# A change to a kernel

A Trainium2 kernel in Tile. Each change is traced through the code before it is run; then its result is given, and at the end why.

## The inputs

From the reference program:

~~~python
D_MODEL = 1024
BATCH = 1
SEQ = 256
DEPTH = 2
HEAD_DIM = 64
DIL_GROUPS = ((128, 1), (512, 4), (2048, 16))
HEADS_PER_DIL_GROUP = 4
N_HEADS_A = HEADS_PER_DIL_GROUP * len(DIL_GROUPS)
N_HEADS_B = 6
N_HEADS_C = 6
N_HEADS = N_HEADS_A + N_HEADS_B + N_HEADS_C
MIX_WIDTH = N_HEADS * HEAD_DIM
WIDTH_A = HEADS_PER_DIL_GROUP * HEAD_DIM
WIDTH_B = N_HEADS_B * HEAD_DIM
WIDTH_C = N_HEADS_C * HEAD_DIM
ROPE_DIM = HEAD_DIM // 4
ROPE_THETA = 500000.0
MOBA_BLOCK = 256
MOBA_TOPK = 3
MOBA_QCHUNK = 32
SB_QBLOCK = 128
D_FF = 4 * D_MODEL
N_BRANCHES = 3
NORM_EPS = 1e-6
IN_COLS = 3 * MIX_WIDTH + N_BRANCHES * D_MODEL
GRID_W = 64
CTX_LEN = 256
MIX_WIDTH_2 = D_MODEL
GROUP_WIDTH = MIX_WIDTH_2 // 2
N_Q_HEADS = GROUP_WIDTH // HEAD_DIM
N_KV_HEADS = N_Q_HEADS // 4
KV_WIDTH = N_KV_HEADS * HEAD_DIM
HYENA_WIDTH = GROUP_WIDTH
HYENA_ORDER = 2
HYENA_SHORT_CONV = 3
HYENA_EMB = 33
HYENA_HIDDEN = 64
HYENA_DECAY_TARGET = 1e-2
HYENA_SHORT_DECAY_PCT = 0.3
Q_BLOCK = 128
def setup_inputs(seed=0):
    out = dict(first_inputs(seed))
    for name, value in second_inputs(seed + 1).items():
        if name != "x":
            out[name + "_2"] = value
    return out
def setup_inputs(seed=0):
    import zlib
    import numpy as np
    out = dict(_drawn_inputs(seed))
    spreads = {}
    factors = {'glob_q_norm_2': 8.0,
     'glob_k_norm_2': 8.0,
     'hy_conv_b_2': 2.932,
     'win_q_norm_2': 8.0,
     'win_k_norm_2': 8.0,
     'win_sink_2': 8.0,
     'nat_q_norm_2': 8.0,
     'nat_k_norm_2': 8.0,
     'nat_rpb_2': 36.111}
    for name, (base, spread) in spreads.items():
        noise = np.random.default_rng([zlib.crc32(name.encode()), seed]).standard_normal(out[name].shape)
        drawn = base * np.exp(spread * noise) if base else spread * noise
        out[name] = jnp.asarray(drawn.astype(out[name].dtype))
    for name, factor in factors.items():
        out[name] = (out[name] * factor).astype(out[name].dtype)
    return out
~~~

## The kernel

This version passes the check below. Parts that the changes do not touch are left out, as marked.

~~~python
import functools
import math
from contextlib import ExitStack
import numpy as np
import concourse.bass as bass
import concourse.tile as tile
from concourse import mybir
F32 = mybir.dt.float32
F32R = mybir.dt.float32r
AF = mybir.ActivationFunctionType
ALU = mybir.AluOpType
PSUM = bass.MemoryType.PSUM
P = 128
T = 256
D = 1024
NCH = D // P
EPS = 1e-6
NEG = -1e30
# ... lines 19 to 27 left out
def _consts1():
# ... lines 29 to 32 left out
    add = lambda m: np.where(m, 0.0, NEG).astype(np.float32)
# ... lines 34 to 38 left out
    rc, rs = _rope1()
    kk = np.arange(P)
    tri = -(kk[:, None] >= kk[None, :]).astype(np.float32)
    parts = {
# ... lines 43 to 60 left out
QK_ORDER = QK_A + QK_B + QK_C
GATE_ORDER = [b * 8 + 2 * i + j for i in range(4) for b in range(3) for j in range(2)]
HYPOS = 33
PERM = np.concatenate([np.arange(64) + 64 * h for p in range(4) for h in (p, p + 4)])
def _consts2():
    t = np.arange(T)
    row, col = (t // 64).astype(np.float32), (t % 64).astype(np.float32)
# ... lines 68 to 74 left out
    blk = np.zeros((P, P), np.float32)
    blk[:64, :64] = blk[64:, 64:] = 1.0 / 64
    q, k = np.arange(T)[:, None], np.arange(T)[None, :]
    band = np.where(np.abs(q - k) <= 128, 0.0, NEG).astype(np.float32)
    return {"blk": np.concatenate([blk, np.ones((P, P), np.float32)], 1), "rope2": np.concatenate([c, s], 1),
            "band": np.concatenate([band[:P], band[P:]], 1)}
def _hyena_consts():
# ... lines 82 to 96 left out
    sh = t + 0.5
# ... lines 98 to 110 left out
SHUF1 = [i ^ 1 for i in range(32)]
# ... lines 112 to 117 left out
def _layout(inputs):
    a = {k: np.asarray(v) for k, v in inputs.items()}
    out = {}
    fm = lambda x: x.T.reshape(NCH, P, -1).transpose(1, 0, 2)
    out["x"], out["ctx"] = fm(a["x"][0]), fm(a["ctx_2"][0])
    qk, vv, gt, oo, uu, dd = [], [], [], [], [], []
    for l in range(2):
        w = a["w_in"][l]
        cols = np.concatenate([np.arange(P) + (0 if t == "q" else 1536) + P * i for t, i in QK_ORDER])
        qk.append(_fm_tiles(w[:, cols]))
        vv.append(_tm_tiles(w[:, 3072:4608], 384))
        cols = np.concatenate([np.arange(P) + 4608 + P * i for i in GATE_ORDER])
# ... lines 130 to 136 left out
    col = lambda v: v.reshape(-1, P).T
# ... lines 138 to 140 left out
    at = lambda names, sizes: dict(zip(names, np.cumsum((0,) + sizes)))
    off = at(("aq", "ak", "av", "hu", "ag", "hg"), (512, 128, 128, 1536, 512, 512))
    r = lambda t, n, p=False: off[t] + (PERM if p else np.arange(n))
    cols = np.concatenate([r("hu", 1536), r("ak", 256), r("aq", 512, True), r("ag", 512, True), r("hg", 512)])
    out["w2e"] = _fm_tiles(w[0][:, cols])
    off = at(("wq", "wk", "wv", "nq", "nk", "nv", "wg", "ng"), (512, 128, 128, 512, 512, 512, 512, 512))
    cols = np.concatenate([r("wk", 256), r("nk", 512), r("wq", 512, True), r("nq", 512), r("wg", 512, True), r("ng", 512)])
    out["w2o"] = _fm_tiles(w[1][:, cols])
    out["w2v"] = _tm_tiles(w[1][:, r("nv", 512)], T, 4)
    rows = np.concatenate([PERM, np.arange(512) + 512])
    out["wo2"] = np.stack([_fm_tiles(a["w_out_2"][l][rows]) for l in range(2)])
# ... lines 152 to 174 left out
    bias = np.where(ok[None], a["nat_rpb_2"][0][:, ri, ci], np.float32(NEG))
# ... lines 176 to 178 left out
class _K:
    NU = {"u": 36, "v": 16}
    def __init__(self, tc, ctx, ins):
        self.tc, self.nc, self.ins = tc, tc.nc, ins
        pool = lambda n, **kw: ctx.enter_context(tc.tile_pool(name=n, bufs=1, **kw))
        self.res, self.wp, self.up, self.tp = pool("res"), pool("w"), pool("u"), pool("t")
        self.ps = pool("ps", space=PSUM)
        self.log_table, self.tanhs = None, []
        self.pending, self.rate = [], 1
        self.flows, self.tail = [], None
    def psum(self, tag="mm"):
        return self.ps.tile([P, 512], F32, name="ps_" + tag, tag=tag, bufs={"mm": 3, "s": 2, "n": 1, "t": 1, "o": 1}[tag])
    def u(self, name, dtype=F32, tag="u"):
        return self.up.tile([P, 512], dtype, name=name, tag=tag, bufs=self.NU[tag])
# ... lines 193 to 195 left out
    def t2(self, name, dtype=F32, tag="q"):
        return self.tp.tile([P, 512], dtype, name=name, tag="t2" + tag, bufs={"a": 8, "q": 4, "h": 4}[tag])
    def t1(self, name, cols=T, tag="q"):
        if cols != T:
            return self.tp.tile([P, cols], F32, name=name, tag=f"t{cols}", bufs=24)
        return self.tp.tile([P, T], F32, name=name, tag="t1" + tag, bufs={"a": 2, "q": 4}[tag])
    def tmp(self, name, cols):
        return self.t1(name) if cols == T else self.t2(name)
    def load(self, src, name="c", tag="u"):
        t = self.u(name, tag=tag)
        t = t[:src.shape[0], :src.shape[1]]
        self.nc.sync.dma_start(t, src)
        return t
# ... lines 209 to 213 left out
    def table(self, after=(), name="natural_log_exp_and_others"):
        return self.behind(self.nc.scalar.preload_act_table_set(name), after)
    def split(self, hi, lo, v):
        self.nc.scalar.copy(hi, v)
        self.nc.vector.tensor_sub(lo, v, hi)
    def raw(self, src, n=1024):
        t = self.wp.tile([P, 1024], F32, name="raw", tag="raw", bufs=5)
        self.nc.sync.dma_start(t[:, :n], src)
        return t[:, :n]
    def weights(self, src, n=1024):
        raw = self.raw(src, n)
        hi = self.wp.tile([P, 1024], F32R, name="hi", tag="hi", bufs=3)
        lo = self.wp.tile([P, 1024], F32R, name="lo", tag="lo", bufs=3)
        self.split(hi[:, :n], lo[:, :n], raw)
        for _ in range(self.rate):
            if self.pending:
                self.pending.pop(0)()
        return hi, lo
    def pause(self, n=1):
        while n and self.flows:
            if next(self.flows[0], self) is self:
                self.flows.pop(0)
            else:
                n -= 1
    def drain(self, n=100):
        for flow in self.flows[:n]:
            for _ in flow:
                pass
        self.flows = self.flows[n:]
    def settle(self):
        if self.tail:
            fn, self.tail = self.tail, None
            fn()
    def mm3(self, out, w, x, start, stop):
        mm = self.nc.tensor.matmul
        (wh, wl), (xh, xl) = w, x
        mm(out, wh, xh, start=start, stop=False)
        mm(out, wh, xl, start=False, stop=False)
        mm(out, wl, xh, start=False, stop=stop)
    def fm(self, *args):
        _run(self.fmg(*args))
    def fmg(self, out, w, at, acts, start=True, stop=True):
        hi, lo = w
        n = len(acts)
        for c in range(n):
            s = slice((at + c) * P, (at + c + 1) * P)
            self.mm3(out, (hi[:, s], lo[:, s]), acts[c], start and c == 0, stop and c == n - 1)
            if c % 4 == 3:
                yield
    def tm(self, srcs, n, h, emit):
        acc = [self.psum() for _ in range(2)]
        for c2, src in enumerate(srcs):
            hi, lo = self.weights(src, 2 * n)
            for t, p in enumerate(acc):
                s = slice(t * P, (t + 1) * P)
                for c in (2 * c2, 2 * c2 + 1):
                    cs = slice((c % 2) * n, (c % 2 + 1) * n)
                    xh, xl = h[c]
                    self.mm3(p[:, :n], (xh[:, s], xl[:, s]), (hi[:, cs], lo[:, cs]), c == 0, c == NCH - 1)
                yield
        for t, p in enumerate(acc):
            emit(t, p[:, :n])
    def rsqrt(self, r, v, t):
        nc = self.nc
        self.last_ln = nc.scalar.activation(r, v, AF.Ln, bias=self.eps[:v.shape[0]])
        if self.log_table:
            self.behind(self.last_ln, [self.log_table])
        nc.scalar.activation(r, r, AF.Exp, scale=-0.5)
        nc.vector.scalar_tensor_tensor(t, v, EPS, r, op0=ALU.add, op1=ALU.mult)
        nc.vector.scalar_tensor_tensor(t, t, -0.5, r, op0=ALU.mult, op1=ALU.mult)
        nc.vector.scalar_tensor_tensor(r, t, 1.5, r, op0=ALU.add, op1=ALU.mult)
    def acc(self):
        return _Squares(self)
    def rstd(self, acc):
        p = self.psum("n")
        acc.mean(p[:, :T])
        r = self.tp.tile([P, T], F32, name="rstd", tag="rstd", bufs=3)
        self.rsqrt(r, p[:, :T], self.t1("nt"))
        return r
    def sigmoids(self, pairs):
# ... lines 294 to 296 left out
        self.table(done)
    def exp(self, *args, **kw):
        self.last_exp = self.nc.scalar.activation(*args, **kw)
    def exp_rows(self, sb, mn, scale, src=None):
        ls = self.t1("ls", 1)
        self.exp(sb, sb if src is None else src, AF.Exp, scale=scale, bias=mn, accum_out=ls)
        return ls
class _Squares:
    def __init__(self, k):
        self.k, self.sum = k, k.tp.tile([P, T], F32, name="acc", tag="acc", bufs=2)
    def add(self, c, x, g=1.0):
# ... lines 308 to 311 left out
        sq = self.k.tp.tile([P, T], F32, name="sq", tag="sq", bufs=2)
        nc.scalar.activation(sq, x, AF.Square, scale=g)
        if c == NCH - 1:
            self.last = sq
        else:
            nc.gpsimd.tensor_add(self.sum, self.sum, sq)
    def mean(self, p):
        for i, a in enumerate((self.sum, self.last)):
            self.k.nc.tensor.matmul(p, self.k.mean, a, start=i == 0, stop=i == 1)
    def mean_tok(self, p, t):
        for i, a in enumerate((self.sum, self.last)):
            self.k.nc.tensor.matmul(p, a[:, t * P:(t + 1) * P], self.k.mean[:, :2], start=i == 0, stop=i == 1)
def _run(pieces):
    for _ in pieces:
        pass
def _flow(parts):
    tail = None
    for part in parts:
        while True:
            try:
                next(part)
            except StopIteration as e:
                if tail:
                    tail()
                tail = e.value
                break
            if tail:
                tail()
                tail = None
            yield
    if tail:
        tail()
def _bc(ap, n):
    return ap[:, None, :].to_broadcast([P, n, ap.shape[-1]])
def _v3(t):
    return t.rearrange("p (a b) -> p a b", b=T)
# ... lines 348 to 353 stand in the diff
    def gx(c, gi):
        g = g1[:, gi * 8 + c:gi * 8 + c + 1]
        hi, lo = k.pair("h")
        nc.scalar.activation(hi, x[c], AF.Copy, scale=g)
        nc.vector.scalar_tensor_tensor(lo, x[c], g, hi, op0=ALU.mult, op1=ALU.subtract)
        return hi, lo
    h = [gx(c, 2 * layers[0]) for c in range(NCH)]
    acc = None
    for l in layers:
        rstd = rtok = None
        qkt, vt, oT = {}, {}, []
        ct = [k.load(ins["c1"][:, 256 + 512 * i:768 + 512 * i], "c1") for i in range(5)]
        ropec, ropes = ct[0][:, :T], ct[0][:, T:]
        maska = (ct[1][:, :384], (ct[2], ct[3][:, :T]))
        maskb = (ct[1][:, 384:], (ct[3][:, T:],))
        maskc, tri = ct[4][:, :384], ct[4][:, 384:]
        def rstd_tok():
            p = k.psum("n")
            for t in range(2):
                acc.mean_tok(p[:, 2 * t:2 * t + 2], t)
            r = k.t1("rtok", 4)
            k.rsqrt(r, p[:, :4], k.t1("ntok", 4))
            return r
        def qk_block(b, rope):
            nonlocal rstd, rtok, acc
            p = k.psum()
            for f in range(2):
                yield from k.fmg(p[:, f * T:(f + 1) * T], first.pop() if first else k.weights(ins["wqk"][l, 2 * b + f]), 0, h)
            if acc is None:
                acc = k.acc()
                for c in range(NCH):
                    acc.add(c, x[c])
# ... lines 386 to 388 left out
            if rope:
                qs, sh = k.t2("qs"), k.t2("sh")
                nc.vector.tensor_tensor(_v3(qs), _v3(p), _bc(rstd, 2), op=ALU.mult)
                nc.vector.stream_shuffle(sh, qs, SHUF8)
                nc.vector.tensor_tensor(_v3(sh), _v3(sh), _bc(ropes, 2), op=ALU.mult)
                nc.vector.tensor_tensor(_v3(qs), _v3(qs), _bc(ropec, 2), op=ALU.mult)
                nc.vector.tensor_add(out, qs, sh)
            else:
                nc.vector.tensor_tensor(_v3(out), _v3(p), _bc(rstd, 2), op=ALU.mult)
            for f in range(2):
                qkt[QK_ORDER[2 * b + f]] = out[:, f * T:(f + 1) * T]
        def v_group(n):
# ... lines 401 to 404 left out
            yield from k.tm([ins["wv"][l, n, i] for i in range(4)], 384, h, emit)
        def pv(o, heads, pT, start, stop):
            for t in range(2):
                for half in range(2):
                    n, off = divmod(heads[half], 6)
                    out, p = (o[_half(half), P * t:T], pT[half][:, T * t:T * t + T - P * t])
                    nc.tensor.matmul(out, vt[n, t][:, off * 64:off * 64 + 64], p, start=start and t == 0, stop=stop and t == 1)
        def softmax_pair(hs, masks):
            ng = len(hs[0])
            prob = []
            for qt in range(2):
                nk = (qt + 1) * P
                sbs = [[k.t2("sb", tag="a")] + ([k.t1("sb", tag="a")] if ng * nk > 512 else []) for _ in range(2)]
                prev = [1e30, 1e30]
                per = 512 // nk
                for i, g in enumerate(range(0, ng, per)):
                    n = min(ng - g, per)
                    sp = [k.psum("s") for _ in range(2)]
                    for j in range(n):
                        for half in range(2):
                            hd, ps = hs[half][g + j], _half(half)
                            nc.tensor.matmul(sp[half][:, j * nk:(j + 1) * nk], qkt["q", hd // 2][ps, qt * P:(qt + 1) * P],
                                             qkt["k", hd // 2][ps, :nk], start=True, stop=True)
                    mask = masks[1][i] if qt else masks[0]
                    for half in range(2):
                        mn = k.t1("mn", 1)
                        nc.vector.tensor_tensor_reduce(out=sbs[half][i][:, :n * nk], in0=sp[half][:, :n * nk], in1=mask, scale=-0.125,
                                                       scalar=prev[half], op0=ALU.add, op1=ALU.min, accum_out=mn)
                        prev[half] = mn
                    if g + per < ng:
                        k.pause(PA[0])
                for half in range(2):
                    sb = [s[:, :min(512, ng * nk - 512 * i)] for i, s in enumerate(sbs[half])]
                    ls = [k.exp_rows(s, prev[half], -1.0) for s in sb]
                    if len(sb) > 1:
                        nc.vector.tensor_add(ls[0], ls[0], ls[1])
                    nc.vector.reciprocal(ls[0], ls[0])
                    for s in sb:
                        nc.vector.tensor_scalar(s, s, ls[0], None, op0=ALU.mult)
                    prob.append(sb)
                k.settle()
                k.pause(PA[1 + qt])
            o = k.psum("o")
            for g in range(ng):
                pT = []
                for half in range(2):
                    tp = k.psum("tn"[half])
                    p0, p1 = prob[half], prob[2 + half]
                    nc.tensor.transpose(tp[:, :P], p0[0][:, g * P:(g + 1) * P], k.ident)
# ... lines 454 to 460 left out
            def tail():
                pv(o, [hs[half][ng - 1] for half in range(2)], pT, ng == 1, True)
                output(o)
            k.tail = tail
        def stick_pair(hds):
# ... lines 466 to 491 left out
            def tail():
                o = k.psum("o")
                pv(o, hds, aa, True, True)
                output(o)
# ... lines 496 to 500 left out
        gates = {}
        def gate(b):
            p = k.psum()
            for f in range(2):
                yield from k.fmg(p[:, f * T:(f + 1) * T], k.weights(ins["wg"][l, 2 * b + f]), 0, h)
            gt = k.u("gt")
            nc.vector.tensor_tensor(_v3(gt), _v3(p), _bc(rstd, 2), op=ALU.mult)
            gates[b % 3, b // 3] = gt
        _run(_flow([qk_block(b, True) for b in range(6)] + [v_group(0), v_group(1)]))
        k.flows = [_flow([qk_block(b, True) for b in range(6, 9)] + [v_group(2)])]
        for p in range(2):
            softmax_pair([[g * 4 + 2 * p + half for g in range(3)] for half in range(2)], maska)
        k.drain()
        k.flows = [_flow([qk_block(b, False) for b in range(9, 12)] + [v_group(3)])]
        for p in range(6, 9):
            softmax_pair([[2 * p], [2 * p + 1]], maskb)
        k.drain()
        k.flows = [_flow([gate(b) for b in range(12)])]
# ... lines 519 to 521 left out
        k.drain()
# ... lines 523 to 529 left out
        for b in range(4):
            ws = [k.weights(ins["wo"][l, 2 * b + f]) for f in range(2)]
# ... lines 532 to 602 left out
    if fill:
# ... lines 604 to 612 left out
        hx = modulate(k, x, lambda c: gg[:, c:c + 1], lambda c: k.ada[:, 0, c, 0:1], rr, 2)
    def finish():
        for c in range(NCH):
            nc.vector.scalar_tensor_tensor(x[c], x[c], g1[:, 32 + c:33 + c], rf, op0=ALU.mult, op1=ALU.mult)
# ... lines 617 to 619 left out
def ada(k):
    nc, ins, g2 = k.nc, k.ins, k.g2
    sc = k.res.tile([P, NCH, 2], F32, name="sc")
# ... lines 623 to 630 left out
    for i, group in enumerate(groups):
        ps = k.psum("o")
# ... lines 633 to 641 left out
        tp = k.psum("o")
# ... lines 643 to 657 left out
def hyena_spectra(k, spec):
    nc, ins = k.nc, k.ins
# ... lines 660 to 663 left out
        ps = k.psum("s")
# ... lines 665 to 685 left out
        raw = k.raw(ins["hft"][:, 512 * t:512 * t + 512], 512)
        hi, lo = k.u("fth", F32R), k.u("ftl", F32R)
# ... lines 688 to 693 left out
    dec = [k.load(ins["dec"][:, 512 * i:512 * i + 512], "dec") for i in range(3)]
    yield
    for o in range(2):
        w3 = [k.load(ins["hw3"][:, 512 * (2 * o + d):512 * (2 * o + d) + 512], "w3") for d in range(2)]
        skip = k.load(ins["skip"][:, 512 * o:512 * o + 512], "skip")
        f = {}
        sq = k.t2("fsq", tag="h")
        for t in range(2):
            for d in range(2):
                ps = k.psum("s")
# ... lines 704 to 706 left out
                if (d, t) == (0, 0):
                    nc.scalar.activation(sq, f[d, t], AF.Square)
                else:
                    s2 = k.t2("fs2", tag="h")
                    nc.scalar.activation(s2, f[d, t], AF.Square)
                    nc.gpsimd.tensor_add(sq, sq, s2)
                yield
        ps = k.psum("s")
        nc.tensor.matmul(ps, k.ones, sq, start=True, stop=True)
        r = k.u("fr")
        k.rsqrt(r, ps, k.t2("fn", tag="h"))
        yield
        for i, op in enumerate((ALU.add, ALU.subtract)):
            eo = []
            for t in range(2):
                v = k.t2("fv", tag="h")
                hi, lo = k.u("fh", F32R), k.u("fl", F32R)
                nc.vector.tensor_tensor(v, f[0, t], f[1, t], op=op)
                k.split(hi, lo, v)
                eo.append((hi, lo))
                yield
            for m in range(2):
                ps = k.psum("s")
                for t in range(2):
                    s = slice(P * (2 * i + m), P * (2 * i + m) + P)
                    k.mm3(ps, (ft[t][0][:, s], ft[t][1][:, s]), eo[t], t == 0, t == 1)
                sp = k.t2("sp", tag="h")
                nc.vector.tensor_mul(sp, ps, r)
                if i == 0:
                    nc.gpsimd.tensor_add(sp, sp, skip)
                nc.sync.dma_start(spec[o][:, 2 * i + m, :], sp)
                if i + m == 0:
                    ny = k.t2("Ny", tag="h")
                    nc.gpsimd.tensor_copy(ny, sp)
                    ps = k.psum("s")
# ... lines 742 to 746 left out
                    nc.sync.dma_start(spec[o][:, 4, :], ny)
                yield
def context(k):
    nc, ins = k.nc, k.ins
    cx = []
    for c in range(0, NCH, 2):
        t = k.u("cx")
        nc.sync.dma_start(_v3(t), ins["ctx"][:, c:c + 2])
        cx += [t[:, :T], t[:, T:]]
    return cx
def modulate(k, xs, scale, shift, r, rate=0):
    nc = k.nc
    h = [k.pair("h") for _ in range(NCH)]
    def chunk(c):
        hi, lo = h[c]
        t = k.t1("mt")
        nc.vector.scalar_tensor_tensor(t, xs[c], scale(c), r, op0=ALU.mult, op1=ALU.mult)
        nc.scalar.activation(hi, t, AF.Identity, bias=shift(c))
        nc.vector.scalar_tensor_tensor(lo, t, shift(c), hi, op0=ALU.add, op1=ALU.subtract)
    assert not k.pending
    if rate:
        k.rate = rate
        k.pending += [functools.partial(chunk, c) for c in range(NCH)]
    else:
        for c in range(NCH):
            chunk(c)
    return h
def modnorm(k, xs, l, j, rate=0):
    acc = k.acc()
    for c in range(NCH):
        acc.add(c, xs[c])
    adc = lambda which: lambda c: k.ada[:, l, 8 * which + c, j:j + 1]
    return modulate(k, xs, adc(1), adc(0), k.rstd(acc), rate)
def block2(k, x, spec):
    nc, ins, g2 = k.nc, k.ins, k.g2
    adc = lambda l, which, c, j: k.ada[:, l, 8 * which + c, j:j + 1]
    gcol = {n: 16 + i for i, n in enumerate(("gq", "gk", "wq", "wk", "nq", "nk"))}
    sink, cwo = 22, 30
    g8 = k.res.tile([P, 22], F32, name="g8")
    nc.vector.tensor_scalar(g8, g2[:, :22], 0.125, None, op0=ALU.mult)
    nsink = k.res.tile([P, 8], F32, name="nsink")
    nc.vector.tensor_scalar(nsink, g2[:, sink:sink + 8], -1.0, None, op0=ALU.mult)
    rope2 = k.load(ins["rope2"], "rope2")
    rc, rs = rope2[:, :T], rope2[:, T:]
    def proj(src, b, hs):
        ws = [k.weights(src[2 * b + f]) for f in range(2)]
        out = []
# ... lines 794 to 819 stand in the diff
        nc.vector.scalar_tensor_tensor(out, out, 1.0, p, op0=ALU.add, op1=ALU.mult)
        return [out[:, :T], out[:, T:]]
# ... lines 822 to 837 stand in the diff
            for a in keys:
                n = a.shape[-1]
                for half in range(2):
                    ps = _half(half)
                    nc.tensor.matmul(sps[half][:, at:at + n], q[ps, t * P:(t + 1) * P], a[ps], start=True, stop=True)
                at += n
            for half, sp in enumerate(sps):
                sb = k.t2("p", tag="a")
                mn = k.t1("mn", 1)
                nc.vector.tensor_reduce(mn, sp[:, n0:nk], mybir.AxisListType.X, ALU.max, negate=True)
                if sc is not None:
                    nc.vector.tensor_tensor(mn, mn, nsink[:, sc + half:sc + half + 1], op=ALU.min)
                if mask:
                    m2 = k.t1("mn", 1)
                    nc.vector.tensor_tensor_reduce(out=sb[:, :n0], in0=sp[:, :n0], in1=mask[half][:, t * T:t * T + n0], scale=-1.0,
                                                   scalar=mn, op0=ALU.add, op1=ALU.min, accum_out=m2)
                    mn = m2
                ls = k.exp_rows(sb[:, n0:nk], mn, 1.0, sp[:, n0:nk])
                if mask:
                    l2 = k.exp_rows(sb[:, :n0], mn, -1.0)
                    nc.vector.tensor_add(ls, ls, l2)
                if sc is not None:
                    es = k.t1("es", 1)
                    nc.scalar.activation(es, g2[:, sink + sc + half:sink + sc + half + 1], AF.Exp, bias=mn)
# ... lines 862 to 895 stand in the diff
        raw = k.raw(ins["hgi"])
# ... lines 897 to 921 stand in the diff
                ch = 2 * b + f
                w = lambda i: g2[:, cwo + 4 * ch + i:cwo + 4 * ch + i + 1]
                a, q = dst[:, f * T:(f + 1) * T], p[:, f * T:(f + 1) * T]
# ... lines 925 to 1023 stand in the diff
            for t in range(2):
                for c in range(NCH):
                    hi, lo = ws[c // 4]
                    cs = slice((c % 4) * T, (c % 4 + 1) * T)
# ... lines 1028 to 1047 stand in the diff
        k = _K(tc, ctx, ins)
        k.table()
        k.g1 = k.res.tile([P, 40], F32, name="g1")
        first = [k.weights(ins["wqk"][0, 0])]
        nc.scalar.dma_start(k.g1, ins["g1"])
        x = [k.res.tile([P, T], F32, name=f"x{c}") for c in range(NCH)]
        for c in range(NCH):
            (nc.scalar if c % 2 else nc.sync).dma_start(x[c], ins["x"][:, c])
        im = k.res.tile([P, 2 * P], F32, name="im")
        nc.scalar.dma_start(im, ins["c1"][:, :2 * P])
        k.ident, k.mean = im[:, :P], im[:, P:]
        k.neg1 = k.res.tile([P, P], F32, name="neg1")
        nc.gpsimd.memset(k.neg1, -1.0)
        k.eps = k.res.tile([P, 1], F32, name="eps")
        nc.gpsimd.memset(k.eps, EPS)
        bo = k.res.tile([P, 2 * P], F32, name="bo")
        k.g2 = k.res.tile([P, 78], F32, name="g2")
        k.blk, k.ones = bo[:, :P], bo[:, P:]
        dp = ctx.enter_context(tc.tile_pool(name="dp", bufs=1, space=bass.MemoryType.DRAM))
        spec = [dp.tile([P, 5, 512], F32, name=f"spec{o}") for o in range(2)]
        steps, more = ada(k), hyena_spectra(k, spec)
        calls = 0
        def rest():
            yield from steps
            k.hc = modnorm(k, context(k), 0, 1, 1)
        def fill(l, at):
            nonlocal calls
            if at == 0:
                if l == 0:
                    nc.sync.dma_start(bo, ins["blk"])
                    nc.sync.dma_start(k.g2, ins["g2"])
                return next(steps) if l == 0 else []
            if at == 1:
# ... lines 1081 to 1085 left out
            if (l, at) == (1, 3):
                _run(left)
                _run(more)
                next(b2)
        left, b2 = rest(), block2(k, x, spec)
        hx = None
        if stop & 3:
            hx = block1(k, x, first, [l for l in range(2) if stop >> l & 1], fill if stop & 4 else None)
        if stop & 4:
# ... lines 1095 to 1098 left out
            for _ in range(1):
                try:
                    b2.send(hx)
                except StopIteration:
                    pass
        for c in range(NCH):
            nc.scalar.dma_start(out[:, c], x[c])
def kernel(**inputs):
    import concourse.bacc as bacc
    from concourse.bass_utils import run_bass_kernel_spmd
    arrays = _layout(inputs)
    nc = bacc.Bacc("TRN2", target_bir_lowering=False, num_devices=1)
    ins = {n: nc.dram_tensor(n, a.shape, mybir.dt.from_np(a.dtype), kind="ExternalInput").ap() for n, a in arrays.items()}
    out = nc.dram_tensor("out_0_dram", (P, NCH, T), F32, kind="ExternalOutput").ap()
# ... lines 1113 to 1117 left out
~~~

## The check

Each version is built for the chip and then run in the instruction-level simulator with its race detector on. The run must end, and the outputs must be finite and agree with the reference within bounds. A version can fail by a data race, a semaphore race, a deadlock, NaN or inf, wrong values, a read of memory that it has not written, or a refusal by the build. The simulator fills memory that was never written with NaN and refuses most reads of bytes that still belong to an earlier tile. Tile gives a tile its slot at its first write; tiles of one tag take their slots in the order in which the code first writes them, while other ready work may be reordered; a deadlock over slots is found when the kernel is built.

## Change 1, to the kernel above

~~~diff
--- before.py
+++ after.py
@@ -348,6 +348,7 @@
 def _half(half):
     return slice(half * 64, half * 64 + 64)
 PA = [1, 1, 2, 1, 3, 1]
+PB = [1, 2, 1, 2, 1]
 def block1(k, x, first, layers=(0, 1), fill=None):
     nc, ins = k.nc, k.ins
     g1 = k.g1
@@ -794,26 +795,28 @@
         for h in hs:
             p = k.psum()
             for f in range(2):
-                k.fm(p[:, f * T:(f + 1) * T], ws[f], 0, h)
+                yield from k.fmg(p[:, f * T:(f + 1) * T], ws[f], 0, h)
             out.append(p)
         return out
     def qknorm(p, n, g, rope, eighth, out):
         sq = k.tmp("qsq", n)
         nc.scalar.activation(sq, p, AF.Square)
-        mp = k.psum("n")
-        nc.tensor.matmul(mp[:, :n], k.blk, sq, start=True, stop=True)
-        r = k.tmp("qr", n)
-        k.rsqrt(r, mp[:, :n], k.tmp("qn", n))
-        gc = (g8 if eighth else g2)[:, gcol[g]:gcol[g] + 1]
-        if not rope:
-            nc.vector.scalar_tensor_tensor(out, p, gc, r, op0=ALU.mult, op1=ALU.mult)
-            return
-        sh = k.tmp("qsh", n)
-        nc.vector.scalar_tensor_tensor(r, p, gc, r, op0=ALU.mult, op1=ALU.mult)
-        nc.vector.stream_shuffle(sh, r, SHUF1)
-        nc.vector.tensor_tensor(_v3(sh), _v3(sh), _bc(rs, n // T), op=ALU.mult)
-        nc.vector.tensor_tensor(_v3(r), _v3(r), _bc(rc, n // T), op=ALU.mult)
-        nc.vector.tensor_add(out, r, sh)
+        def later():
+            mp = k.psum("n")
+            nc.tensor.matmul(mp[:, :n], k.blk, sq, start=True, stop=True)
+            r = k.tmp("qr", n)
+            k.rsqrt(r, mp[:, :n], k.tmp("qn", n))
+            gc = (g8 if eighth else g2)[:, gcol[g]:gcol[g] + 1]
+            if not rope:
+                nc.vector.scalar_tensor_tensor(out, p, gc, r, op0=ALU.mult, op1=ALU.mult)
+                return
+            sh = k.tmp("qsh", n)
+            nc.vector.scalar_tensor_tensor(r, p, gc, r, op0=ALU.mult, op1=ALU.mult)
+            nc.vector.stream_shuffle(sh, r, SHUF1)
+            nc.vector.tensor_tensor(_v3(sh), _v3(sh), _bc(rs, n // T), op=ALU.mult)
+            nc.vector.tensor_tensor(_v3(r), _v3(r), _bc(rc, n // T), op=ALU.mult)
+            nc.vector.tensor_add(out, r, sh)
+        return later
     def silu2(p, tanh):
         out = k.u("sg")
         k.tanhs.append(k.behind(nc.scalar.activation(out, p, AF.Tanh, scale=0.5), [tanh]))
@@ -822,16 +825,18 @@
     def values(p):
         vf, out = k.t1("vf"), k.u("vt")
         nc.scalar.copy(vf, p)
-        tp = k.psum("n")
-        for t in range(2):
-            nc.tensor.transpose(tp[:, t * P:(t + 1) * P], vf[:, t * P:(t + 1) * P], k.ident)
-        nc.scalar.copy(out[:, :T], tp[:, :T])
-        return [out[:, :P], out[:, P:T]]
-    def attend(o, q, keys, vs, mask=None, sc=None):
+        def later():
+            tp = k.psum("n")
+            for t in range(2):
+                nc.tensor.transpose(tp[:, t * P:(t + 1) * P], vf[:, t * P:(t + 1) * P], k.ident)
+            nc.scalar.copy(out[:, :T], tp[:, :T])
+        return [out[:, :P], out[:, P:T]], later
+    def attend(out, q, keys, vs, mask=None, sc=None):
         nk = sum(a.shape[-1] for a in keys)
         n0 = keys[0].shape[-1] if mask else 0
         nt = nk // P
         pT = [[k.t2("pT", tag="a") for _ in range(nt // 2)] for _ in range(2)]
+        prob = []
         for t in range(2):
             sps = [k.psum("s") for _ in range(2)]
             at = 0
@@ -862,34 +867,42 @@
                     nc.vector.tensor_add(ls, ls, es)
                 nc.vector.reciprocal(ls, ls)
                 nc.vector.tensor_scalar(sb[:, :nk], sb[:, :nk], ls, None, op0=ALU.mult)
+                prob.append(sb)
+            if t == 0:
+                k.settle()
+            k.pause(PB[t])
+        for t in range(2):
+            for half in range(2):
                 tp = k.psum("t")
                 for i in range(nt):
-                    nc.tensor.transpose(tp[:, i * P:(i + 1) * P], sb[:, i * P:(i + 1) * P], k.ident)
+                    nc.tensor.transpose(tp[:, i * P:(i + 1) * P], prob[2 * t + half][:, i * P:(i + 1) * P], k.ident)
                 for i in range(nt // 2):
                     nc.scalar.copy(_v3(pT[half][i])[:, :, t * P:(t + 1) * P], tp[:, i * T:(i + 1) * T].rearrange("p (a b) -> p a b", b=P))
-        for i in range(nt):
-            for half in range(2):
-                nc.tensor.matmul(o[_half(half), :T], vs[half][i][:, :64], _v3(pT[half][i // 2])[:, i % 2, :], start=i == 0, stop=i == nt - 1)
+                k.pause(PB[2])
+        def tail():
+            o = k.psum("o")
+            for i in range(nt):
+                for half in range(2):
+                    nc.tensor.matmul(o[_half(half), :T], vs[half][i][:, :64], _v3(pT[half][i // 2])[:, i % 2, :], start=i == 0, stop=i == nt - 1)
+            nc.scalar.copy(out, o[:, :T])
+        k.tail = tail
     def attend_pairs(fn, out, start=0, stop=2):
         for i in range(start, stop):
             os_ = k.u("os", tag="v")
             for f in range(2):
-                o = k.psum("o")
-                fn(o, 2 * i + f)
-                nc.scalar.copy(os_[:, f * T:(f + 1) * T], o[:, :T])
                 out.append(os_[:, f * T:(f + 1) * T])
+                fn(out[-1], 2 * i + f)
     def gated(o, sg, out):
         y = k.t1("y")
         nc.vector.scalar_tensor_tensor(y, sg, 0.5, o, op0=ALU.mult, op1=ALU.mult)
         hi, lo = k.pair("y")
         k.split(hi, lo, y)
         out.append((hi, lo))
-    def project_out(l, y, j, xx, at=0):
-        n = len(y)
+    def project_out(y, j, xx):
         for c in range(NCH):
             p = k.psum()
-            k.fm(p[:, :T], k.weights(ins["wo2"][l, c, :, at * P:(at + n) * P], n * P), 0, y)
-            nc.vector.scalar_tensor_tensor(xx[c], p[:, :T], adc(l, 2, c, j), xx[c], op0=ALU.mult, op1=ALU.add)
+            k.fm(p[:, :T], k.weights(ins["wo2"][0, c]), 0, y)
+            nc.vector.scalar_tensor_tensor(xx[c], p[:, :T], adc(0, 2, c, j), xx[c], op0=ALU.mult, op1=ALU.add)
     def tables():
         fw, gi = (k.u("fwh", F32R), k.u("fwl", F32R)), [(k.u("gih", F32R), k.u("gil", F32R)) for _ in range(2)]
         k.split(*fw, k.raw(ins["hfw"], 512))
@@ -897,25 +910,22 @@
         for i in range(2):
             k.split(*gi[i], raw[:, 512 * i:512 * i + 512])
         return fw, gi
-    vs, qs, sg, os_ = [], [[], []], [[], []], [[], []]
-    hx, finish = (yield) or (None, None)
-    kt = k.u("kall")
-    hs = [k.hc, hx or modnorm(k, x, 0, 0)]
-    for s in range(2):
-        p, = proj(ins["w2e"], 6, hs[s:s + 1])
-        qknorm(p[:, :T], T, "gk", s == 1, False, kt[:, s * T:(s + 1) * T])
-        vs += values(p[:, T:])
-        for b in range(2):
-            p, = proj(ins["w2e"], 7 + b, hs[s:s + 1])
-            q = k.u("q")
-            qknorm(p, 512, "gq", s == 1, True, q)
-            qs[s] += [q[:, :T], q[:, T:]]
-        keys = [kt if s else kt[:, :T]]
-        vh = [[v[:, _half(half)] for v in vs[:4 if s else 2]] for half in range(2)]
-        attend_pairs(lambda o, pr: attend(o, qs[s][pr], keys, vh), os_[s])
-    parts = {}
+    vs, qs, os_, kt, parts = [None, None], [[], []], [[], []], k.u("kall"), {}
+    def kv(s):
+        p, = yield from proj(ins["w2e"], 6, hs[s:s + 1])
+        vs[s], values_ = values(p[:, T:])
+        norm = qknorm(p[:, :T], T, "gk", s == 1, False, kt[:, s * T:(s + 1) * T])
+        def later():
+            norm()
+            values_()
+        return later
+    def query(s, b):
+        p, = yield from proj(ins["w2e"], 7 + b, hs[s:s + 1])
+        q = k.u("q")
+        qs[s] += [q[:, :T], q[:, T:]]
+        return qknorm(p, 512, "gq", s == 1, True, q)
     def hyena_in(b):
-        for s, p in enumerate(proj(ins["w2e"], b, hs)):
+        for s, p in enumerate((yield from proj(ins["w2e"], b, hs))):
             dst = k.u("part")
             parts[s, b // 2, b % 2] = dst
             for f in range(2):
@@ -925,99 +935,126 @@
                 nc.scalar.activation(a, q, AF.Identity, scale=w(1), bias=w(3))
                 nc.vector.scalar_tensor_tensor(a[:, 1:], q[:, :T - 1], w(0), a[:, 1:], op0=ALU.mult, op1=ALU.add)
                 nc.vector.scalar_tensor_tensor(a[:, :T - 1], q[:, 1:], w(2), a[:, :T - 1], op0=ALU.mult, op1=ALU.add)
-    def hyena_conv(s, o):
-        Ae, Ao, Be, Bo, Ny = sp[o]
-        sides = []
-        for op in (ALU.add, ALU.subtract):
-            e = k.t2("he", tag="h")
+    class Conv:
+        def __init__(self, s, o):
+            self.s, self.o = s, o
+        def front(self):
+            self.sides = []
+            for half, op in enumerate((ALU.add, ALU.subtract)):
+                e = k.t2("he", tag="h")
+                for i in range(2):
+                    z = _v3(parts[self.s, self.o, i])
+                    nc.vector.tensor_tensor(e[:, i * T:(i + 1) * T].rearrange("p (a b) -> p a b", a=2), z[:, :, :P], z[:, :, 255:127:-1], op=op)
+                tp = k.psum("tn"[half])
+                for c in range(4):
+                    nc.tensor.transpose(tp[:, c * P:(c + 1) * P], e[:, c * P:(c + 1) * P], k.ident)
+                eh, el = k.u("eh", F32R, "v"), k.u("el", F32R, "v")
+                k.split(eh, el, tp)
+                self.sides.append((eh, el))
+        def middle(self):
+            Ae, Ao, Be, Bo, Ny = sp[self.o]
+            self.Y = []
+            for cols, ms in ((((0, 0), (1, 2)), (Ae, Be, Ny)), (((1, 3), (0, 1)), (Ao, Bo, Ao))):
+                zp = []
+                for side, col in cols:
+                    q = k.psum("s")
+                    w = slice(P * col, P * col + P)
+                    k.mm3(q, (fw[0][:, w], fw[1][:, w]), self.sides[side], True, True)
+                    zp.append(q)
+                for m0, m1, op in ((ms[0], ms[1], ALU.subtract), (ms[1], ms[2], ALU.add)):
+                    t0, t1 = k.t2("h0", tag="h"), k.t2("h1", tag="h")
+                    nc.vector.tensor_mul(t0, zp[0], m0)
+                    nc.vector.tensor_mul(t1, zp[1], m1)
+                    nc.vector.tensor_tensor(t0, t0, t1, op=op)
+                    yh, yl = k.u("Yh", F32R, "v"), k.u("Yl", F32R, "v")
+                    k.split(yh, yl, t0)
+                    self.Y.append((yh, yl))
+                k.pause(PB[3])
+        def back(self):
+            s, o = self.s, self.o
             for i in range(2):
-                z = _v3(parts[s, o, i])
-                nc.vector.tensor_tensor(e[:, i * T:(i + 1) * T].rearrange("p (a b) -> p a b", a=2), z[:, :, :P], z[:, :, 255:127:-1], op=op)
-            tp = k.psum("t")
-            for c in range(4):
-                nc.tensor.transpose(tp[:, c * P:(c + 1) * P], e[:, c * P:(c + 1) * P], k.ident)
-            eh, el = k.u("eh", F32R, "v"), k.u("el", F32R, "v")
-            k.split(eh, el, tp)
-            sides.append((eh, el))
-        Y = []
-        for cols, ms in ((((0, 0), (1, 2)), (Ae, Be, Ny)), (((1, 3), (0, 1)), (Ao, Bo, Ao))):
-            zp = []
-            for side, col in cols:
-                q = k.psum("s")
-                w = slice(P * col, P * col + P)
-                k.mm3(q, (fw[0][:, w], fw[1][:, w]), sides[side], True, True)
-                zp.append(q)
-            for m0, m1, op in ((ms[0], ms[1], ALU.subtract), (ms[1], ms[2], ALU.add)):
-                t0, t1 = k.t2("h0", tag="h"), k.t2("h1", tag="h")
-                nc.vector.tensor_mul(t0, zp[0], m0)
-                nc.vector.tensor_mul(t1, zp[1], m1)
-                nc.vector.tensor_tensor(t0, t0, t1, op=op)
-                yh, yl = k.u("Yh", F32R, "v"), k.u("Yl", F32R, "v")
-                k.split(yh, yl, t0)
-                Y.append((yh, yl))
-        for i in range(2):
-            out = k.psum("o")
-            for c in (2 * i, 2 * i + 1):
-                w = slice(c * P, c * P + P)
-                for n, (yh, yl) in enumerate(Y):
-                    gh, gl = gi[n // 2]
-                    g = slice(T * (n % 2), T * (n % 2) + T)
-                    k.mm3(out[:, (c % 2) * T:(c % 2) * T + T], (yh[:, w], yl[:, w]), (gh[:, g], gl[:, g]), n == 0, n == 3)
-            nc.vector.tensor_mul(parts[s, o + 1, i], out, parts[s, o + 1, i])
-    if finish:
-        finish()
-    tanh = k.table([k.last_ln], "exp_and_others")
-    for b in range(4):
-        hyena_in(b)
+                out = k.psum("o")
+                for c in (2 * i, 2 * i + 1):
+                    w = slice(c * P, c * P + P)
+                    for n, (yh, yl) in enumerate(self.Y):
+                        gh, gl = gi[n // 2]
+                        g = slice(T * (n % 2), T * (n % 2) + T)
+                        k.mm3(out[:, (c % 2) * T:(c % 2) * T + T], (yh[:, w], yl[:, w]), (gh[:, g], gl[:, g]), n == 0, n == 3)
+                nc.vector.tensor_mul(parts[s, o + 1, i], out, parts[s, o + 1, i])
+    hx, finish = (yield) or (None, None)
+    hs = [k.hc, hx or modnorm(k, x, 0, 0)]
+    _run(_flow([kv(0)] + [query(0, b) for b in range(2)]))
+    k.flows = [_flow([kv(1)] + [query(1, b) for b in range(2)])]
+    for s in range(2):
+        if s:
+            k.drain(1)
+            if finish:
+                finish()
+            tanh = k.table([k.last_ln], "exp_and_others")
+            k.flows.append(_flow([hyena_in(b) for b in range(4)]))
+        keys = [kt if s else kt[:, :T]]
+        v = vs[0] + vs[1] if s else vs[0]
+        vh = [[a[:, _half(half)] for a in v] for half in range(2)]
+        attend_pairs(lambda o, pr: attend(o, qs[s][pr], keys, vh), os_[s])
+    k.pause()
+    k.settle()
+    k.drain()
     fw, gi = tables()
     sp = []
-    for o in range(2):
-        sp.append([k.load(spec[o][:, i, :], "spec") for i in range(5)])
-        for s in (1, 0):
-            hyena_conv(s, o)
-        if o == 0:
-            for b in (4, 5):
-                hyena_in(b)
-    ys = [[], []]
-    for b in range(4):
-        for s, p in enumerate(proj(ins["w2e"], 9 + b, hs)):
+    def spectra(o):
+        ts = [k.t2("spec", tag="a") for _ in range(5)]
+        for i, t in enumerate(ts):
+            nc.sync.dma_start(t, spec[o][:, i, :])
+        sp.append(ts)
+    def gates(b):
+        for s, p in enumerate((yield from proj(ins["w2e"], 9 + b, hs))):
             for f, g in enumerate(silu2(p, tanh)):
                 gated(os_[s][2 * b + f] if b < 2 else parts[s, 2, b - 2][:, f * T:(f + 1) * T], g, ys[s])
+    ys = [[], []]
+    convs = [Conv(s, o) for o in range(2) for s in (1, 0)]
+    k.flows = [_flow([hyena_in(b) for b in (4, 5)])]
+    spectra(0)
+    for i, conv in enumerate(convs):
+        if i == 2:
+            k.drain()
+            spectra(1)
+            k.flows = [_flow([gates(b) for b in range(1)])]
+        conv.front()
+        if i:
+            convs[i - 1].back()
+        k.pause(PB[4])
+        conv.middle()
+    k.drain()
+    convs[-1].back()
+    _run(_flow([gates(b) for b in range(1, 4)]))
     k.log_table = k.table(k.tanhs)
     cx = context(k)
-    project_out(0, ys[1], 0, x)
+    project_out(ys[1], 0, x)
     hx = modnorm(k, x, 1, 0, 1)
-    project_out(0, ys[0], 1, cx)
+    project_out(ys[0], 1, cx)
     hs = [modnorm(k, cx, 1, 1, 2), hx]
     band = k.load(ins["band"], "band")
     kw, vw = k.u("kw"), [None, None]
     q, sg, os_, kn, vn = {}, [], [], {}, {}
     def queries(b, g, eighth):
-        p, = proj(ins["w2o"], b, [hx])
+        p, = yield from proj(ins["w2o"], b, [hx])
         t = k.u("q")
-        qknorm(p, 512, g, eighth, True, t)
         for f in range(2):
             q[2 * (b - 3) + f] = t[:, f * T:(f + 1) * T]
-    for b in range(2):
-        queries(3 + b, "wq", True)
-    for s, p in enumerate(proj(ins["w2o"], 0, hs)):
-        qknorm(p[:, :T], T, "wk", s == 1, False, kw[:, (1 - s) * T:(2 - s) * T])
-        vw[1 - s] = values(p[:, T:])
-    vw = vw[0] + vw[1]
-    vh = [[v[:, _half(half)] for v in vw] for half in range(2)]
-    attend_pairs(lambda o, pr: attend(o, q[pr], [kw[:, :T], kw[:, T:]], vh, [band, band], 2 * pr), os_)
-    def neighbours(o, pr):
-        bias = [k.load(ins["rpb"][2 * pr + half], "rpb", "v") for half in range(2)]
-        b = pr // 2
-        f = slice((pr % 2) * T, (pr % 2 + 1) * T)
-        at = [(2 * pr + half) % 4 * 64 for half in range(2)]
-        attend(o, q[4 + pr], [kn[b, s][:, f] for s in (1, 0)],
-               [[vn[b, s][:, t * T + a:t * T + a + 64] for s in (1, 0) for t in range(2)] for a in at], bias)
-    for b in range(2):
-        for s, p in enumerate(proj(ins["w2o"], 1 + b, hs)):
+        return qknorm(p, 512, g, eighth, True, t)
+    def window():
+        todo = []
+        for s, p in enumerate((yield from proj(ins["w2o"], 0, hs))):
+            vw[1 - s], values_ = values(p[:, T:])
+            todo += [qknorm(p[:, :T], T, "wk", s == 1, False, kw[:, (1 - s) * T:(2 - s) * T]), values_]
+        return lambda: [f() for f in todo]
+    def near_keys(b):
+        todo = []
+        for s, p in enumerate((yield from proj(ins["w2o"], 1 + b, hs))):
             kn[b, s] = k.u("kn")
-            qknorm(p, 512, "nk", False, False, kn[b, s])
-        queries(5 + b, "nq", False)
+            todo.append(qknorm(p, 512, "nk", False, False, kn[b, s]))
+        return lambda: [f() for f in todo]
+    def near_values(b):
         ws = [k.weights(ins["w2v"][b, i]) for i in range(2)]
         for s in range(2):
             p = k.psum()
@@ -1028,20 +1065,45 @@
                     xh, xl = hs[s][c]
                     ts = slice(t * P, (t + 1) * P)
                     k.mm3(p[:, t * T:(t + 1) * T], (xh[:, ts], xl[:, ts]), (hi[:, cs], lo[:, cs]), c == 0, c == NCH - 1)
+                    if c % 4 == 3:
+                        yield
             vn[b, s] = k.u("vn")
             nc.scalar.copy(vn[b, s], p)
-        if b == 0:
-            attend_pairs(neighbours, os_, 0, 1)
-    tanh = k.table([k.last_ln], "exp_and_others")
-    attend_pairs(neighbours, os_, 1, 2)
-    for b in range(4):
-        p, = proj(ins["w2o"], 7 + b, [hx])
-        sg += silu2(p, tanh)
-    for at in (0, 4):
+    def near(b):
+        return _flow([near_keys(b), queries(5 + b, "nq", False), near_values(b)])
+    def neighbours(o, pr):
+        bias = [k.load(ins["rpb"][2 * pr + half], "rpb", "v") for half in range(2)]
+        b = pr // 2
+        f = slice((pr % 2) * T, (pr % 2 + 1) * T)
+        at = [(2 * pr + half) % 4 * 64 for half in range(2)]
+        attend(o, q[4 + pr], [kn[b, s][:, f] for s in (1, 0)],
+               [[vn[b, s][:, t * T + a:t * T + a + 64] for s in (1, 0) for t in range(2)] for a in at], bias)
+    def gate(b):
+        p, = yield from proj(ins["w2o"], 7 + b, [hx])
+        sg.extend(silu2(p, tanh))
+    def project(at):
         y = []
         for c in range(at, at + 4):
             gated(os_[c], sg[c], y)
-        project_out(1, y, 0, x, at)
+        for c in range(NCH):
+            p = k.psum()
+            yield from k.fmg(p[:, :T], k.weights(ins["wo2"][1, c, :, at * P:(at + 4) * P], 4 * P), 0, y)
+            nc.vector.scalar_tensor_tensor(x[c], p[:, :T], adc(1, 2, c, 0), x[c], op0=ALU.mult, op1=ALU.add)
+    _run(_flow([queries(3 + b, "wq", True) for b in range(2)] + [window()]))
+    vh = [[v[:, _half(half)] for v in vw[0] + vw[1]] for half in range(2)]
+    k.flows = [near(0)]
+    attend_pairs(lambda o, pr: attend(o, q[pr], [kw[:, :T], kw[:, T:]], vh, [band, band], 2 * pr), os_)
+    k.drain()
+    k.flows = [near(1)]
+    attend_pairs(neighbours, os_, 0, 1)
+    k.drain()
+    tanh = k.table([k.last_ln], "exp_and_others")
+    k.flows = [_flow([gate(b) for b in range(4)] + [project(0)])]
+    attend_pairs(neighbours, os_, 1, 2)
+    k.pause(2)
+    k.settle()
+    k.drain()
+    _run(project(4))
 def _program(tc, ins, out, stop=7):
     nc = tc.nc
     with ExitStack() as ctx:
~~~

### Trace

1. Hunks in order.
- `PB = [1, 2, 1, 2, 1]`: pause counts.
- `proj` becomes a generator; tags raw (5), hi and lo (3 each), PSUM "mm" (3).
- `qknorm`: the Square into `sq` stays; the rest moves to `later`; tags "t2q" (4), "t1q" (4), PSUM "n", and `p` stays live longer.
- `values`: transposes deferred; `vf` ("t1q"), `out` ("u").
- `attend`: four `sb` kept in `prob`; PV deferred to `k.tail`; tags "t2a" (8), PSUM "s", "t", "o".
- `project_out`: layer 0 only.
- `kv`, `query`, `hyena_in` as flows; `Conv` split into front, middle, back; tags "v" (16), "t2h" (4).
- `spectra` moves from "u" to "t2a"; `gates` as a flow.
- Layer 1: `queries`, `window`, `near_*`, `gate`, `project` as flows; tag "u" (36) and the "y" pairs.

2. "t2a" in `attend`, nk = 512, nt = 4. There are 4 `pT` and 4 `sb`, 8 tiles for 8 slots. Slots are given at first write. The next `attend` writes `sb` for t=0 (2 slots) while the 4 old `pT` live; the old `sb` are finished. `k.settle()` at t == 0 emits the old PV, which frees the old `pT`. Then 2 more `sb`, then 4 `pT`: 8 at the peak. The settle line closes it.

3. "t2a" in `spectra`. Five tiles each; the last tail is settled first. `spectra(1)` takes 3 free slots and 2 freed by `convs[1].middle()`, written earlier in the code. The loads wait only on earlier work.

4. `values` and `qknorm` in `window`: can "t1q" (4 slots) run out? Writes before the tail: vf0, sq0, vf1, sq1, all four slots. Two corrections matter: `k.tmp("qsq", n)` with n = T gives `k.t1(name)`, tag `"t1" + "q"`, bufs 4, and `vf = k.t1("vf")` has the same tag. So both are in one pool. `todo` is [norm0, values0, norm1, values1]. norm0: the matmul into "n" reads sq0, its only reader, so sq0's slot frees. `r = k.tmp("qr", n)` is first written by the Ln and takes that slot. Held now: vf0, vf1, sq1, r0.

5. Next in `rsqrt`: `nc.vector.scalar_tensor_tensor(t, v, EPS, r, ...)` first writes `t` = `k.tmp("qn", n)`, also "t1q". It needs a fifth slot. The candidates:
- r0 is read by this instruction and later ones.
- vf0 frees after the transposes of values0, which write `tp = k.psum("n")`. Tag "n" has one slot, held by `mp` of norm0, and `mp` is `v` in this very instruction. The slot frees only once `t` is written.
- sq1 frees after norm1's matmul into another "n" tile, blocked the same way.
- vf1 frees after values1's transposes into "n", blocked too.
Every release but r0's passes through PSUM "n", which waits on `qn`, which waits on a "t1q" slot. The cycle is closed and does not depend on the schedule.

6. Could the order differ? Tiles of one tag are first written in code order: in "t1q" vf0, sq0, vf1, sq1, r0, qn0; in "n" mp0, tp0, mp1, tp1. `window` runs its whole `for s, p in enumerate(...)` loop before it returns the lambda, with no yield inside, so all four early writes precede r0. `proj` returns both `p` because `hs` has two entries there: `hs = [modnorm(k, cx, 1, 1, 2), hx]`. The old code ran `qknorm` whole and then `values` whole per s, with at most sq, r, qn, sh alive. The bufs line `{"a": 2, "q": 4}` is not in the diff. The deadlock holds.

7. `kv(s)` for comparison. vf, sq held; norm: r takes a third slot, qn the fourth or sq's, `qsh` for s == 1 takes a freed one (sq or qn done). Peak vf, r and qn or sh, within 4. The pending `modulate` chunks use "mt" in "t1q" briefly; a chunk writes and reads its `t` without touching "n". This place fits.

8. `near_keys`: "t2q" (4). sq0, sq1 held; norm0: r0, qn0 take slots three and four; no rope. norm1: sq0 is free. The tail runs after the first `next` of `queries`, which holds the third "mm" bank; its `sq` comes later. This fits.

9. PSUM "mm" at `window`. The tail of `queries(4)` runs after the first piece of `window`; live are its `p` and window's first `p`. Window's second `p` is the third. Within 3. In `hyena_in` and `gates` both `p` are consumed at the end of the part.

10. Stale names. `k.drain(1)` finishes `kv(1)` and `query(1, b)` with their final tail before s = 1 reads `kt` and `vs[1]`. For s = 0 `keys = [kt[:, :T]]`, written by the tail of `kv(0)` inside `_run`. `near(0)` is drained before `neighbours` for pr 0 and 1; `near(1)` before pr 2 and 3. `attend`'s tail captures its arguments, so `vh` rebinding is harmless.

11. `project(0)` reads `os_[0..3]`, settled long before, and `sg[0..3]` from `gate(0)`, `gate(1)`, earlier in the same flow. `project(4)` follows `k.settle()` and `k.drain()`. `gates(0)` reads `os_[s][0:2]`, settled; `gates(2)` and `gates(3)` read `parts[s, 2, ·]` after `convs[-1].back()`.

12. "v" in `Conv`. 4 `os_` tiles of layer 0 live. At `front` of conv i: 8 Y tiles of conv i-1 plus 4 sides, total 16. `back` of i-1 frees 8 before `middle` writes 8. Exactly 16, which fits. `convs[2].front()` reads `parts[1, 1, ·]`, updated by `convs[0].back()` at i = 1; `convs[3].front()` follows `convs[1].back()` at i = 2. `convs[2].back()` needs `parts[1, 2, ·]`, drained at i == 2.

13. Tag "u" (36) and the "y" pairs. The `pair` method is left out, so the "y" count cannot be formed. "u" gains longer overlaps and loses the ten spectra tiles; no total is formed here, and a shortage would also appear as a slot deadlock. No pool grows, since no bufs change, no tag is added and no tag gets a larger tile.

14. Weighing. The one certain fault is in `window`: four "t1q" slots held by vf0, vf1, sq1 and r0, while `qn` needs a fifth and all releases but r0's wait on the single "n" bank that `qn`'s own writer still reads. It arises on every schedule, and a slot deadlock is found at build, before any run could show a race or wrong value. The forecast is a deadlock.

Verdict before the run: it deadlocks (chance of passing: 4 in 100).

### Result

The version deadlocked.

~~~text
DeadlockException: Deadlock detected!
Tile ps_n_15142 (needed by I-15143, InstMatmult from kernel.py::831) is waiting for a slot of tag 'n' of pool 'ps' (bufs=1); all of that tag's slots are held by ps_n_15132.
Tile hi_15488 (needed by I-15490, InstTensorCopy from kernel.py::217) is waiting for a slot of tag 'hi' (without tag= or offset=, a tile's tag is its name) of pool 'w' (bufs=3); all of that tag's slots are held by hi_15210, hi_15216, hi_15482.
Tile qn_15135 (needed by I-15138, InstTensorScalarPtr from kernel.py::282) is waiting for a slot of tag 't1q' of pool 't' (bufs=4); all of that tag's slots are held by qr_15134, qsq_15130, vf_15122, vf_15127.
Tile raw_16254 (needed by I-16255, InstDMACopy from kernel.py::221) is waiting for a slot of tag 'raw' (without tag= or offset=, a tile's tag is its name) of pool 'w' (bufs=5); all of that tag's slots are held by raw_15486, raw_15585, raw_15591, raw_16002, raw_16008.
Tile ps_mm_15321 (needed by I-15322, InstMatmult from kernel.py::250) is waiting for a slot of tag 'mm' of pool 'ps' (bufs=3); all of that tag's slots are held by ps_mm_15009, ps_mm_15073, ps_mm_15220.
If the tiles on a line above must be live at the same time, raise bufs= for their tag or give some of them another tag.
  line 1175, in kernel: with tile.TileContext(nc) as tc:
~~~

## Trying a fix

Steps 4 and 5 found it: `qn_15135` waits on "t1q", held by `qr_15134`, `qsq_15130`, `vf_15122`, `vf_15127`, while `ps_n_15142` waits behind `ps_n_15132`. A repair must free both `vf` before `norm0`; reordering `todo` does so and keeps every call deferred.

~~~diff
--- before.py
+++ after.py
@@ -1047,5 +1047,6 @@
         for s, p in enumerate((yield from proj(ins["w2o"], 0, hs))):
             vw[1 - s], values_ = values(p[:, T:])
-            todo += [qknorm(p[:, :T], T, "wk", s == 1, False, kw[:, (1 - s) * T:(2 - s) * T]), values_]
+            todo.insert(s, values_)
+            todo.append(qknorm(p[:, :T], T, "wk", s == 1, False, kw[:, (1 - s) * T:(2 - s) * T]))
         return lambda: [f() for f in todo]
     def near_keys(b):
~~~

The list becomes values0, values1, norm0, norm1. Both transposes pass through "n" needing no new "t1q" tile and free both `vf`. Then sq0, sq1, r0 and qn0 are at most four, and norm1 follows norm0's last read. The "mm" banks free after that. The remaining risk is a later fault in `near` or `project` that this one hid; the printed counts there fit, though the "y" count rests on left-out lines. Chance of passing: 86 in 100.

The patched version passed the check.

The pass confirms that reordering `todo` cures the fault for the check and that no later slot shortage stops the build; the patched version was not run on a chip. Every call stays deferred; `norm0` merely comes behind both transposes in "n". "A repair must free both `vf` before `norm0`" is too strong: with `vf0` alone freed, vf1, sq1, r0 and qn0 fit. The forecast's "y" count rested on left-out lines.

## Why change 1 failed

Tiles that live together need a slot each, and deferring a closure keeps what it will read alive; the rule comes from the message and the `bufs` in `t1`. Before the change the code issued all of a `qknorm` before the `vf` of the same `s`, and both for one `s` before the next, so no norm had all four early tiles written ahead of its temporaries.

On a chip. The build stops while the instructions are being ordered, so no program exists and nothing reaches a chip.

The trace in hindsight. Steps 4 and 5 decided it, and both hold; step 6 showed that the order of first writes admits no way out. Step 7's conclusion that `kv` fits stands, and the patched version passes with `norm()` still before `values_()` in `kv`. Step 6's list of the old code's tiles leaves out the first `vf`, which may still live beside the second norm's tiles; its argument about the new order does not need that list. Step 13 formed no total for "u" or "y". The patch leaves their `bufs` as they are, and its pass shows that they do not run into a slot deadlock in the patched version.

To carry over. When a change defers the second half of several helpers into closures, list per tag the tiles held when the first closure runs and add the temporaries it writes. If that exceeds `bufs`, follow the release of each holder. The build deadlocks when every one of them waits on the blocked instruction, either directly or through a slot of another tag, as here through the one slot of "n".
